# A change to a kernel

A Trainium2 kernel in raw Bass for eight cores. Each change is traced through the code before it is run; then its result is given, and at the end why.

## The inputs

From the reference program:

~~~python
D_MODEL = 2048
BATCH = 4
SEQ = 2048
DEPTH = 2
DEC_BATCH = 128
DEC_SEQ = 8
PAST_LEN = 16384
PAGE_SIZE = 128
D_POOL = D_MODEL // 4
D_SCONV = 3 * D_MODEL // 8
D_CCONV = D_MODEL - D_POOL - D_SCONV
POOL_WINDOWS = (2, 4, 8, 16)
N_POOL_GROUPS = len(POOL_WINDOWS)
POOL_GROUP = D_POOL // N_POOL_GROUPS
POOL_BUF = max(POOL_WINDOWS) - 1
SCONV_K = 3
CCONV_K = 31
FFN_CONV_K = 3
D_FF = 5632
D_IN = D_POOL + 3 * D_SCONV + 2 * D_CCONV
EPS = 1e-6
kernel_name = "hybrid_pool_shortconv_conformer_decoder_step"
def setup_inputs(seed: int = 0) -> dict:
    key = jax.random.key(seed)
    ks = jax.random.split(key, 24)
    f32 = jnp.float32
    nrm = lambda k, shape, s: jax.random.normal(k, shape, f32) * s
    return {
        "x_prompt": nrm(ks[0], (BATCH, SEQ, D_MODEL), 1.0),
        "x_sample": nrm(ks[1], (DEC_BATCH, DEC_SEQ, D_MODEL), 1.0),
        "state_pool": nrm(ks[2], (DEPTH, DEC_BATCH, POOL_BUF, D_POOL), 1.0),
        "state_sconv": nrm(ks[3], (DEPTH, DEC_BATCH, SCONV_K - 1, D_SCONV), 1.0),
        "state_cconv": nrm(ks[4], (DEPTH, DEC_BATCH, CCONV_K - 1, D_CCONV), 0.5),
        "state_ffn": nrm(ks[5], (DEPTH, DEC_BATCH, FFN_CONV_K - 1, 2 * D_FF), 1.0),
        "norm1_g": 1.0 + nrm(ks[6], (DEPTH, D_MODEL), 0.02),
        "w_in": nrm(ks[7], (DEPTH, D_MODEL, D_IN), D_MODEL ** -0.5),
        "pool_w": nrm(ks[8], (DEPTH, N_POOL_GROUPS, POOL_GROUP, POOL_GROUP), POOL_GROUP ** -0.5),
        "pool_scale": 1.0 + nrm(ks[9], (DEPTH, D_POOL), 0.02),
        "sconv_w": nrm(ks[10], (DEPTH, SCONV_K, D_SCONV), SCONV_K ** -0.5),
        "cconv_w": nrm(ks[11], (DEPTH, CCONV_K, D_CCONV), CCONV_K ** -0.5),
        "cconv_b": nrm(ks[12], (DEPTH, D_CCONV), 0.02),
        "cconv_norm_g": 1.0 + nrm(ks[13], (DEPTH, D_CCONV), 0.02),
        "w_out": nrm(ks[14], (DEPTH, D_MODEL, D_MODEL), D_MODEL ** -0.5),
        "norm2_g": 1.0 + nrm(ks[15], (DEPTH, D_MODEL), 0.02),
        "w_up": nrm(ks[16], (DEPTH, D_MODEL, 2 * D_FF), D_MODEL ** -0.5),
        "ffn_conv_w": nrm(ks[17], (DEPTH, FFN_CONV_K, 2 * D_FF), FFN_CONV_K ** -0.5),
        "w_down": nrm(ks[18], (DEPTH, D_FF, D_MODEL), D_FF ** -0.5),
        "final_norm_g": 1.0 + nrm(ks[19], (D_MODEL,), 0.02),
    }
~~~

## The kernel

This version passes the check below. Parts that the changes do not touch are left out, as marked.

~~~python
from contextlib import ExitStack
import numpy as np
import concourse.bass as bass
import concourse.mybir as mybir
from concourse.bass_utils import run_bass_kernel_spmd
F32 = mybir.dt.float32
BF16 = mybir.dt.bfloat16
AF = mybir.ActivationFunctionType
ALU = mybir.AluOpType
MUL, ADD, SUB = ALU.mult, ALU.add, ALU.subtract
AX = mybir.AxisListType
D = 2048
DEPTH = 2
SEQ = 2048
D_POOL, D_SC, D_CC = 512, 768, 768
D_FF = 5632
D_IN = 4352
HC = 586
EPS = 1e-6
NCORES = 8
NHALF = 11
NF = 44
UPS = [range(0, 20), range(20, 41)]
PLAIN = range(41, 44)
DOWNS = [[(0, 20), (20, 24)], [(0, 20), (20, 20)]]
GROUPS = [range(f, f + 4) for f in range(0, 20, 4)] + [PLAIN] + [range(f, f + 4) for f in range(20, 40, 4)] + [range(40, 41)]
WORKED = [*UPS[0], *PLAIN, *UPS[1]]
ENDING = WORKED[-1]
F_ROW, NF_ROW = 40, 4
NP = 1072
NS = 128
T = NP + NS
KEEP = 30
W = T - KEEP
LO_GLU, LO_SHORT, LO_POOL = (0, 30), (27, 30), (15, 30)
LO = 30
FIRST = 32
NY = NP - FIRST
# ... lines 39 to 41 left out
    def add(name, c):
        nonlocal n
        off[name] = n
        n += c
# ... lines 46 to 59 left out
VOFF, NVM, NV = _vec_layout()
def _pack_vecs(inp):
    v = np.zeros((DEPTH, 128, NV), np.float32)
    def put(l, name, arr):
        a = np.asarray(arr, np.float32).reshape(-1, 128).T
        v[l, :, VOFF[name]:VOFF[name] + a.shape[1]] = a
# ... lines 66 to 83 left out
    def __init__(self, sem, step, name, book):
        self.sem, self.step, self.name, self.book = sem, step, name, book
        self.n = 0
        self.seen = {}
    def hit(self, *key):
        self.n += self.step
        self.seen[key] = self.n
        return self.sem, self.step
    def at(self, *key):
        if self.book is None:
            return self.sem, self.step
        return self.sem, self.book[self.name][key]
    def last(self):
        return self.sem, self.n
def weight_ring(uses):
    place, holder, p = {}, {}, 0
    for key, nk, freed in uses:
        n = (nk + 7) // 8
        if p % NHALF + n > NHALF:
            p += NHALF - p % NHALF
        halves = [(p + j) % NHALF for j in range(n)]
        p += n
        place[key] = (halves[0], list(dict.fromkeys(holder[h] for h in halves if h in holder)))
        for h in halves:
            holder[h] = freed
    return place
_NC_CACHE = {}
def build_program():
    counted = _emit(bass.Bass("TRN2", target_bir_lowering=False), None)
    nc = bass.Bass("TRN2", target_bir_lowering=False)
    _emit(nc, counted)
    return nc
def _emit(nc, book):
    def din(name, shape):
        return nc.dram_tensor(name, list(shape), F32, kind="ExternalInput").ap()
    def dout(name, shape):
        return nc.dram_tensor(name, list(shape), F32, kind="ExternalOutput").ap()
    xin_d = din("xT", [16, 128, T])
    xres_d = nc.dram_tensor("xres", [16, 128, W], F32, kind="Internal").ap()
    uraw_d = nc.dram_tensor("uraw", [DEPTH, 2 * len(PLAIN), 128, W], F32, kind="Internal").ap()
# ... lines 124 to 143 left out
    def sb(name, shape, dt):
        return es.enter_context(nc.sbuf_tensor("sb_" + name, shape, dt))
# ... lines 146 to 152 left out
    R0 = sb("R0", [128, T], F32)
# ... lines 154 to 168 left out
    EW = 1206
    PW = 1425
    TB0, TB1 = 3 * EW, 3 * EW + T
    OX = TB1 + W
    ar = sb("ar", [128, OX + 784], F32)
    E = [ar[:, k * EW:(k + 1) * EW] for k in range(3)]
    tb0 = ar[:, TB0:TB0 + T]
    tb1 = ar[:, TB1:TB1 + W]
    PB = [ar[:, k * PW:(k + 1) * PW] for k in range(3)]
# ... lines 178 to 187 left out
    ps_all = es.enter_context(nc.psum_tensor("ps", [128, 4096], F32))
# ... lines 189 to 191 left out
    def sig(name, step=1):
        s = Sig(es.enter_context(nc.semaphore(name)), step, name, book)
        seen[name] = s.seen
        return s
    pe_done = sig("tensor_done")
    act_done = sig("scalar_done")
    dve_done = sig("vector_done")
# ... lines 199 to 202 left out
    x_in = [sig(f"x_landed{k}", 16) for k in range(16)]
# ... lines 204 to 221 left out
    def V(name, c=0, n=1):
        o = VOFF[name] + c
        return vecs[:, o:o + n]
    def slot(m):
        return mixR[:, m * W:(m + 1) * W] if m < 16 else hR[:, (m - 16) * W:(m - 15) * W]
    def act_slot(f):
        return slot(f if f < 20 else f - 20)
    def pair(k):
        return ps_all[:, 1024 * k:1024 * k + 1024]
    def two(ps):
        return ps.rearrange("p (b c) -> p b c", b=2)[:, :, 0:HC // 2]
    def by2(ap):
        return ap.rearrange("p (b c) -> p b c", b=2)
    def ccf(i):
        return mixF[:, i * W:(i + 1) * W]
    def vbf(i):
        return E[i % 2].bitcast(BF16)
    def cols(n):
        return [(c, min(512, n - c)) for c in range(0, n, 512)]
    def cols_at(n):
        return [(c0, c0, m) for c0, m in cols(n)]
    def thirds(n):
        return [(512 * b, b * (n // 3), n // 3) for b in range(3)]
    def spread(ps, n):
        return ps.rearrange("p (b c) -> p b c", b=3)[:, :, 0:n // 3]
    def by3(ap):
        return ap.rearrange("p (b c) -> p b c", b=3)
    def conv_start(kind, l):
        return (0, LO - 2 - LO_SHORT[l]) if kind == "s" and l == 0 else (FIRST - KEEP, 0)
    def windows(base, c0, n):
        first = base[:, c0:c0 + NS]
        return bass.AP(first.tensor, first.offset, [list(first.ap[0]), [16, n], [1, NS]])
    def tap_weights(i, t0, n):
        o = VOFF[("cw", t0)]
        return vecs[:, o:o + 6 * n].rearrange("p (t c) -> p t c", c=6)[:, :, i:i + 1].to_broadcast([128, n, NS])
    def tap_room(i):
        if i < 4:
            return mixF[:, 4 * W:6 * W], ((0, 16), (16, 31))
        first = 5 * W if i == 4 else 13 * W // 2
        return mixF[:, first:first + W], ((0, 8), (8, 16), (16, 24), (24, 31))
    NK = NP - LO
    VT_P, VS = 544, 574
    SHIFT_W = 1070
    S_OFF = [NP - lo for lo in LO_SHORT]
    FS_OFF = NK
    P_OFF, PS_OFF = 15, 15 + NK
    O1 = D_POOL
    O4 = D_POOL + 3 * D_SC
    KWIN = (2, 4, 8, 16)
    LAST = DEPTH - 1
# ... lines 272 to 283 left out
    def x_start(dc):
        return mixF[:, dc * T:(dc + 1) * T] if dc < 7 else hRF[:, (dc - 7) * T:(dc - 6) * T] if dc < 15 else mixF[:, 0:T]
    def x_tile(phase, dc):
        if phase[0] == "O":
            if dc < 4:
                return hRF[:, 8 * T - (dc + 1) * W:8 * T - dc * W]
            k = (dc + 5) % 14
            return bigF[:, k * W:(k + 1) * W]
        if phase == ("D", LAST, 1):
            return bigF[:, dc * W:(dc + 1) * W] if dc < 14 else E[dc - 14][:, 0:W]
        return xD[dc % 4]
    def w_wide(wd, l, k0, nk, pr):
        return wd[l, k0 * 128:(k0 + nk) * 128, pr * 256:pr * 256 + 256].rearrange("(kc p) c -> p kc c", p=128)
    def w_cols(wd, l, row0, nk, col0):
        return wd[l, row0:row0 + nk * 128, col0:col0 + 128].rearrange("(kc p) c -> p kc c", p=128)
    def down_blocks(l, part):
        n = DOWNS[l][part][1]
        return list(range(0, n, 4))
    def down_rows(l, part):
        n = DOWNS[l][part][1]
        return [*range(20), 21, 22, 23, 20] if n == 24 else list(range(n))
# ... lines 305 to 331 left out
    place = weight_ring([(key, nk, freed or key) for key, _, nk, freed in loads])
    def wq(l, f, side, kh):
        half = place[("W", l, f, side, kh)][0]
        return wr[:, half * 8:half * 8 + 8, :]
    def wide(half, n=8):
        return wr[:, half * 8:half * 8 + n, :].rearrange("p (a b) c -> p a (b c)", b=2)
    def flat(w):
        return w.rearrange("p a b -> p (a b)")
    def pairs_of(part, f):
        return (3, 2, 1) if (UPS[part][-1] - f) % 2 == 0 else (0, 1, 2)
    def group(f):
        return next(n for n, g in enumerate(GROUPS) if f in g)
    def states_of(ap, n):
        g = GROUPS[n]
        return ap.rearrange("p (a b c) -> p a b c", a=2, b=4)[:, :, g[0] % 4:g[-1] % 4 + 1, :]
    def worked_before(f):
        n = WORKED.index(f)
        return WORKED[n - 1] if n else None
    tile_of, bank_of = {}, {}
    def shifts(q, l, i):
        for j in (2 * q, 2 * q + 1):
            for s in range(4):
                yield slot(12 + j)[32 * s:32 * s + 32, 0:SHIFT_W], vbf(i)[32 * j:32 * j + 32, s:s + SHIFT_W], (l, i, j, s)
    @block.sync
    def _(sp):
        for dc in range(16):
            if dc in (3, 6):
                kind = "G" if dc == 3 else "A"
                sp.wait_ge(*w_in[place[(kind, 0, 0)][0]].at(kind, 0, 0))
            if dc == 15:
                sp.wait_ge(*act_done.at("h", 0, 0))
            sp.dma_start(out=x_start(dc), in_=xin_d[dc]).then_inc(*x_in[dc].hit("start"))
        def conv_state(l, i):
            if i < 2:
                sp.wait_ge(*dve_done.at("E", l))
            else:
                sp.wait_ge(*dve_done.at("taps", l, i - 2))
                sp.wait_ge(*cs_out[i % 2].at(l, i - 2))
            sp.dma_start(out=E[i % 2][:, VS + NS:VS + NS + 480], in_=stc_d[l, i]).then_inc(*cs_in[i % 2].hit(l, i))
        def short_state(l, i):
            if i < 2:
                sp.wait_ge(*dve_done.at("taps", l, 4 + i))
                sp.wait_ge(*cs_out[i].at(l, 4 + i))
            elif i == 2:
                sp.wait_ge(*dve_done.at("c3", "s", l, 0, 2, 1))
            else:
                sp.wait_ge(*dve_done.at("pd", l, pool_before[i]))
                sp.wait_ge(*ps_out.at(l, pool_before[i]))
            sp.dma_start(out=E[i % 2][:, S_OFF[l] + NS:S_OFF[l] + NS + 32], in_=sts_d[l, i]).then_inc(*ss_in[i % 2].hit(l, i))
        def pool_state(l, i, g):
            if g == 0:
                sp.wait_ge(*dve_done.at("pd", l, 1))
                sp.wait_ge(*ps_out.at(l, 1))
            else:
                sp.wait_ge(*dve_done.at("pz", l, i))
            sp.dma_start(out=PB[0][:, PS_OFF + NS:PS_OFF + NS + 240], in_=stp_d[l, g]).then_inc(*ps_in.hit(l, g))
        def ffn_states(l, n):
            if n >= 2:
                sp.wait_ge(*act_done.at("fst", l, GROUPS[n - 2][-1], 1))
            elif l > 0:
                sp.wait_ge(*act_done.at("fst", l - 1, GROUPS[n - 2][-1], 1))
            sp.dma_start(out=stX[n % 2], in_=stf_d[l, GROUPS[n][0] // 4].rearrange("p (a b) -> p a b", b=32)).then_inc(*fst_in[n % 2].hit(l, n))
        def raw_store(l, n):
            sp.wait_ge(*act_done.at("raw", l, PLAIN[n // 2], n % 2))
            sp.dma_start(out=uraw_d[l, n], in_=rawb[n % 4]).then_inc(*raw_out[n % 4].hit(l, n))
        def raw_load(l, n, side):
            before = worked_before(PLAIN[n])
            sp.wait_ge(*dve_done.at("c3", "f", l, (before, side), 2, 1))
            sp.wait_ge(*act_done.at("op", l, before, side))
            sp.wait_ge(*raw_out[(2 * n + side) % 4].at(l, 2 * n + side))
            sp.dma_start(out=E[side][:, 0:W], in_=uraw_d[l, 2 * n + side]).then_inc(*raw_in[side].hit(l, PLAIN[n]))
        def x_load(phase, dc):
            if phase == ("O", 0):
                src = xin_d[dc, :, LO:T]
            else:
                src = xres_d[dc]
                sp.wait_ge(*x_out[dc].last())
            sp.dma_start(out=x_tile(phase, dc), in_=src).then_inc(*x_in[dc].hit(*phase))
        def x_store(phase, dc):
            sp.wait_ge(*dve_done.at("ev", *phase, dc))
            sp.dma_start(out=xres_d[dc], in_=x_tile(phase, dc)).then_inc(*x_out[dc].hit(*phase))
        def x_stream(phase, norm):
            for dc in range(16):
                x_store(phase, dc)
# ... lines 416 to 418 left out
                elif 0 < dc < 13:
                    sp.wait_ge(*x_out[dc - 1].last())
                    if norm is not None:
                        sp.wait_ge(*act_done.at("h", norm, dc - 1))
                    x_load(phase, dc + 3)
                if phase[2:] == (0,) and dc in (2, 6):
                    for side in range(2):
                        raw_load(phase[1], dc // 4 + 1, side)
        for l in range(DEPTH):
# ... lines 428 to 432 left out
            for i in range(6):
# ... lines 434 to 436 left out
                for dst, src, key in shifts(0, l, i):
                    sp.dma_start(out=dst, in_=src).then_inc(*shifted[0].hit(*(key[:2] if key[2:] == (1, 3) else key)))
                if 0 < i < 5:
                    conv_state(l, i + 1)
            for i in range(6):
                short_state(l, i)
                if i == 0 and l > 0:
                    for dc in range(12, 16):
                        sp.wait_ge(*x_out[dc].last())
                for dc in range(2 * i, min(2 * i + 2, 9)):
                    x_load(("O", l), dc)
# ... lines 448 to 454 left out
            if l < LAST:
                sp.wait_ge(*dve_done.at("ev", "O", l, 0))
                sp.wait_ge(*act_done.at("Q", l, 0))
                sp.dma_start(out=vecs[:, 0:NVM], in_=vecs_d[l + 1, :, 0:NVM]).then_inc(*mvec_in[l + 1].hit("v"))
# ... lines 459 to 461 left out
            def states_out(n):
                sp.wait_ge(*act_done.at("op", l, GROUPS[n][-1], 1))
                sp.dma_start(out=states_of(o_ffn[l, GROUPS[n][0] // 4], n), in_=states_of(oS.rearrange("p a b -> p (a b)"), n)).then_inc(*fs_out.hit(l, n))
                if n + 2 < len(GROUPS):
                    ffn_states(l, n + 2)
# ... lines 467 to 474 left out
            for n in range(5, 11):
                states_out(n)
            if l < LAST:
                for dc in range(12, 16):
                    sp.wait_ge(*x_out[dc].last())
                for dc in range(4):
                    x_load(("D", l, 1), dc)
                states_out(11)
                x_stream(("D", l, 1), 2 * l + 2)
            else:
                states_out(11)
                sp.wait_ge(*pe_done.at("P4", l, ENDING))
                for dc in range(4):
                    x_load(("D", l, 1), dc)
                sp.wait_ge(*dve_done.at("slot", l, ENDING))
                for dc in range(4, 16):
                    sp.wait_ge(*dve_done.at("ev", "D", l, 1, dc - 4))
                    x_load(("D", l, 1), dc)
        sp.dma_start(out=gfin, in_=fng_d.broadcast_to([128, D])).then_inc(*fng_in.hit("fng"))
        for ti, (_c, n, dst, r0) in enumerate(rows_y):
            sp.wait_ge(*dve_done.at("y", ti))
            sp.dma_start(out=dst[r0:r0 + n, :], in_=ybuf[ti % 3][0:n, :]).then_inc(*y_out[ti % 3].hit(ti))
        for k in range(2):
            sp.wait_ge(*cs_out[k].at(LAST, 4 + k))
            sp.wait_ge(*ss_out[k].at(LAST, 4 + k))
        sp.wait_ge(*ps_out.at(LAST, 0))
        for s in (fs_out, *y_out):
            sp.wait_ge(*s.last())
    @block.gpsimd
    def _(pool):
        for n, (key, src, nk, _freed) in enumerate(loads):
            kind, l, i = key[:3]
            if 1 < n < 5:
                pool.wait_ge(*x_in[5 * n - 5].at("start"))
            if kind == "G" and i == 0 and l > 0:
                pool.wait_ge(*pe_done.at("Q", l - 1, 0))
            half, before = place[key]
            for ended in before:
                pool.wait_ge(*pe_done.at(*ended))
            dst = wide(half, nk) if kind in "OD" else wr[:, half * 8:half * 8 + nk, :]
            pool.dma_start(out=dst, in_=src).then_inc(*w_in[half].hit(*key))
            if kind == "A" and i == 1:
                pool.dma_start(out=poolw[:], in_=pool_w_d[l].rearrange("g c d -> c g d")).then_inc(*pw_in.hit(l))
            if key[:3] == ("D", LAST, 1) and key[3] > 3 and key[4] == 0:
                if key[3] == 4:
                    for dc in range(12, 16):
                        pool.wait_ge(*x_out[dc].at("D", LAST, 0))
                k = key[3] - 4
                r = (F_ROW + k) * 128
                pool.dma_start(out=wrow[:, k, :], in_=w_down_d[LAST, r:r + 128, :]).then_inc(*wrow_in.hit(k))
    @block.tensor
    def _(pe):
        held = [None] * 8
        turn = {"tile": 0, "bank": 0}
        def claim(banks, freed):
            for s, key in dict.fromkeys(held[b] for b in banks if held[b] is not None):
                pe.wait_ge(*s.at(*key))
            for b in banks:
                held[b] = freed
        def tile(user, freed):
            k = turn["tile"] % 2
            turn["tile"] += 1
            claim(range(3 * k, 3 * k + 3), freed)
            tile_of[user] = pAB[k]
            return pAB[k]
        def bank(user, freed):
            k = turn["bank"] % 2
            turn["bank"] += 1
            claim([6 + k], freed)
            bank_of[user] = pC[:, k * 512:k * 512 + 512]
            return bank_of[user]
        def between(user, freed):
            k = turn["tile"] % 2
            claim(range(3 * k, 3 * k + 3), freed)
            tile_of[user] = pAB[k]
            return pAB[k]
        def side_tile(user, side, freed):
            claim(range(4 * side, 4 * side + 3), freed)
            tile_of[user] = ps_all[:, 2048 * side:2048 * side + 1536]
            return tile_of[user]
        def proj(key, lo, gates=None, middle=None):
            half, _ = place[key]
            pe.wait_ge(*w_in[half].at(*key))
            ps = tile(key, (act_done, ("raw",) + key[1:]) if key[0] == "U" else (dve_done, ("ev",) + key))
            blocks = cols_at(T - lo) if key[0] == "A" else thirds(T - lo)
            src = hB if key[0] == "U" else hA[:, :, lo:T]
            for k in range(16):
                if gates is not None:
                    pe.wait_ge(*act_done.at(*gates, k))
                if k == 8 and middle is not None:
                    middle()
                for p0, c0, n in blocks:
                    ins = pe.matmul(ps[:, p0:p0 + n], lhsT=wr[:, half * 8 + k, :], rhs=src[:, k, c0:c0 + n], start=(k == 0), stop=(k == 15))
            ins.then_inc(*pe_done.hit(*key))
        def first_projections():
            tiles = []
            for kind in "GA":
                key = (kind, 0, 0)
                tiles.append((place[key][0], tile(key, (dve_done, ("ev",) + key)), thirds(T) if kind == "G" else cols_at(T)))
            for k in range(16):
                pe.wait_ge(*(dve_done if k % 2 else act_done).at("h", 0, k))
                for kind, (half, ps, blocks) in zip("GA", tiles):
                    if k == 0:
                        pe.wait_ge(*w_in[half].at(kind, 0, 0))
                    for p0, c0, n in blocks:
                        ins = pe.matmul(ps[:, p0:p0 + n], lhsT=wr[:, half * 8 + k, :], rhs=hA[:, k, c0:c0 + n], start=(k == 0), stop=(k == 15))
                    if k == 15:
                        ins.then_inc(*pe_done.hit(kind, 0, 0))
        def norm_sums(norm, after, lo):
            key = ("S", norm)
            width = (T - lo) // 3
            pe.wait_ge(*dve_done.at("n", norm, 15))
            turn["bank"] += turn["bank"] % 2
            b0, b1 = bank(key, (act_done, key)), bank(key, (act_done, key))
            spare = [tile_of[after][:, 512 * b + width:512 * b + 512] for b in range(2)]
            tile_of[key] = []
            c0 = 0
            for dst, m in ((b0, 512), (b1, 512), (spare[0], 512 - width), (spare[1], T - lo - 1536 + width)):
                ins = pe.matmul(dst[:, 0:m], lhsT=onesB[:], rhs=fin_n[:, c0:c0 + m], start=True, stop=True)
                tile_of[key].append((dst[:, 0:m], c0, m))
                c0 += m
            ins.then_inc(*pe_done.hit(*key))
        def conv31(l, i):
            ps = (between if i == 5 else tile)(("K", l, i), (act_done, ("K", l, i)))
            for s in shifted:
                pe.wait_ge(*s.at(l, i))
            pe.wait_ge(*dve_done.at("tapm", l, i))
            u0 = LO - KEEP
            blocks = [(0, 0, 348), (512, 348, 348), (1024, 696, NK - 696)]
            for q in range(8):
                for p0, c0, n in blocks:
                    for j in range(4):
                        u = u0 + 4 * q + c0
                        ins = pe.matmul(ps[32 * j:32 * j + 32, p0:p0 + n], lhsT=tapm[:, 4 * q + j, :], rhs=slot(12 + j)[:, u:u + n],
                                        start=(q == 0), stop=(q == 7))
            ins.then_inc(*pe_done.hit("K", l, i))
        def pool_product(l, g):
            pe.wait_ge(*dve_done.at("pd", l, g))
            ps = between(("Q", l, g), (act_done, ("Q", l, g)))
            for p0, c0, n in thirds(W):
                ins = pe.matmul(ps[:, p0:p0 + n], lhsT=poolw[:, g, :], rhs=slot(kslot[g])[:, c0:c0 + n], start=True, stop=True)
            ins.then_inc(*pe_done.hit("Q", l, g))
        def product(name, l, f, ps, lhsT, rhs, start):
            for k in range(8):
                for p0, c0 in ((0, 0), (512, HC // 2)):
                    ins = pe.matmul(ps[:, p0:p0 + HC // 2], lhsT=lhsT[:, k, :], rhs=rhs[:, k, c0:c0 + HC // 2],
                                    start=start and k == 0, stop=k == 7,
                                    skip_group_check=not start)
            ins.then_inc(*pe_done.hit(name, l, f))
        def landed(l, f, side, kh):
            key = ("W", l, f, side, kh)
            pe.wait_ge(*w_in[place[key][0]].at(*key))
        def summed(w):
            return w.rearrange("p (a b) -> p a b", a=8)
        def first_product(l, part, f):
            c, _, _ = pairs_of(part, f)
            landed(l, f, 0, 0)
            claim((2 * c, 2 * c + 1), (act_done, ("C12", l, f)))
            product("P1", l, f, pair(c), wq(l, f, 0, 0), B11, True)
# ... lines 634 to 646 left out
        def late_products(l, part, f):
            c, p7, _ = pairs_of(part, f)
            pe.wait_ge(*dve_done.at("S4", l, f))
            pe.wait_ge(*act_done.at("v", l, f))
            product("P3", l, f, pair(c), summed(S4), B22, False)
            landed(l, f, 1, 1)
            pe.wait_ge(*dve_done.at("C22", l, f))
            product("P4", l, f, pair(p7), wq(l, f, 1, 1), T4, False)
        def down(l, part, dc, steps, ps=None):
# ... lines 656 to 658 left out
                ps = side_tile(key, dc % 2, (dve_done, ("ev",) + key))
            order = down_rows(l, part)
            for n in steps:
                k = order[n]
                block = ("D", l, part, dc // 2, k // 4 * 4)
                if n % 4 == 0:
                    pe.wait_ge(*w_in[place[block][0]].at(*block))
                w = wide(place[block][0])[:, k % 4, dc % 2 * 128:dc % 2 * 128 + 128]
                if dc == 0:
# ... lines 668 to 677 left out
        for l in range(DEPTH):
# ... lines 679 to 689 left out
            def norm_sum():
                ps = between(("csum", l), (act_done, ("csum", l)))
                pe.wait_ge(*dve_done.at("csum", l, 5))
                for p0, c0, n in thirds(W):
                    ins = pe.matmul(ps[:, p0:p0 + n], lhsT=onesB[:], rhs=slot(15)[:, c0:c0 + n], start=True, stop=True)
                ins.then_inc(*pe_done.hit("csum", l))
# ... lines 696 to 710 left out
            for dc in range(16):
                key = ("O", l, dc)
                for c in range(4):
                    block = ("O", l, dc // 2, c)
                    pe.wait_ge(*w_in[place[block][0]].at(*block))
                ps = tile(key, (dve_done, ("ev",) + key))
                for j, k in enumerate(out_order):
                    w = wide(place[("O", l, dc // 2, k // 4)][0])[:, k % 4, dc % 2 * 128:dc % 2 * 128 + 128]
                    if dc == 0 and k in mix_gate:
                        s, ev = mix_gate[k]
                        pe.wait_ge(*s.at(*ev))
                    for p0, c0, n in thirds(W):
                        ins = pe.matmul(ps[:, p0:p0 + n], lhsT=w, rhs=slot(kslot[k])[:, c0:c0 + n],
# ... lines 724 to 750 left out
        for ti, (c0, n, _d, _r) in enumerate(rows_y):
            ps = pRow[ti % 2]
            claim(range(4 * (ti % 2), 4 * (ti % 2) + 4), (dve_done, ("y", ti)))
            for kc in range(16):
                if ti == 0 and kc == 15:
                    pe.wait_ge(*dve_done.at("ev", "D", LAST, 1, 15))
                pe.matmul(ps[0:n, kc * 128:kc * 128 + 128], lhsT=x_tile(("D", LAST, 1), kc)[:, c0:c0 + n], rhs=identF[:], is_transpose=True,
                          start=(kc % 4 == 0), stop=False)
# ... lines 759 to 768 left out
        def x_done(norm, c, gname, x, h, total):
            n = W if norm else T
            if c > 2:
                act.wait_ge(*dve_done.at("n", norm, c - 2))
            act.activation(out=(total if c == 0 else E[c % 2])[:, 0:n], in_=x[:, 0:n], func=AF.Square).then_inc(*act_done.hit("nsq", norm, c))
            if norm or c % 2 == 0:
                act.activation(out=h, in_=x[:, 0:n], func=AF.Copy, scale=V(gname, c)).then_inc(*act_done.hit("h", norm, c))
        def inverse_root(key, pieces, out, inv_n):
            act.wait_ge(*pe_done.at(*key))
            for src, dst in pieces:
                act.activation(out=dst, in_=src, func=AF.Ln, bias=epsT[:], scale=inv_n).then_inc(*act_done.hit(*key))
            act.wait_ge(*act_done.last())
            act.activation(out=out, in_=out, func=AF.Exp, scale=-0.5).then_inc(*act_done.hit("R", *key))
        def norm_root(norm, lo):
            inverse_root(("S", norm), [(src, R0[:, lo + c0:lo + c0 + n]) for src, c0, n in tile_of[("S", norm)]], R0[:, lo:T], 1.0 / D)
        def conv_state_out(l, i):
            act.wait_ge(*cs_in[i % 2].at(l, i))
            act.wait_ge(*dve_done.at("ev", "A", l, i))
            act.dma_start(out=o_cconv[l, i], in_=E[i % 2][:, VT_P:VS + 480]).then_inc(*cs_out[i % 2].hit(l, i))
        def short_state_out(l, i):
            act.wait_ge(*dve_done.at("ev", "H", l, i))
            act.dma_start(out=o_sconv[l, i], in_=E[i % 2][:, S_OFF[l] - 2:S_OFF[l] + 32]).then_inc(*ss_out[i % 2].hit(l, i))
        def pool_state_out(l, g):
            act.wait_ge(*ps_in.at(l, g))
            act.wait_ge(*dve_done.at("ev", "P", l, g))
            act.dma_start(out=o_pool[l, g], in_=PB[0][:, PS_OFF - 15:PS_OFF + 240]).then_inc(*ps_out.hit(l, g))
        def conv_out(l, i):
            act.wait_ge(*pe_done.at("K", l, i))
            c = LO - KEEP
            if i > 3:
                act.wait_ge(*dve_done.at("taps", l, i - 1))
            ps = tile_of[("K", l, i)]
            act.activation(out=ccf(i)[:, 0:696].rearrange("p (b c) -> p b c", b=2), in_=ps[:, 0:1024].rearrange("p (b c) -> p b c", b=2)[:, :, 0:348],
                           func=AF.Identity, bias=V("cb", i)).then_inc(*act_done.hit())
            act.activation(out=ccf(i)[:, 696:NK], in_=ps[:, 1024:1024 + NK - 696], func=AF.Identity, bias=V("cb", i)).then_inc(*act_done.hit("K", l, i))
        def conv_square(l, i):
            c = LO - KEEP
            act.wait_ge(*act_done.at("K", l, i))
            act.wait_ge(*dve_done.at("taps", l, i))
            if i > 1:
                act.wait_ge(*dve_done.at("csum", l, i - 1))
            act.activation(out=(tb1 if i == 0 else E[2])[:, c:W], in_=ccf(i)[:, c:W], func=AF.Square).then_inc(*act_done.hit("csq", l, i))
        def norm_out(l, i):
            c = LO - KEEP
            act.wait_ge(*dve_done.at("cn", l, i))
            act.activation(out=slot(2 * i)[:, c:W], in_=ccf(i)[:, c:W], func=AF.Silu).then_inc(*act_done.hit("cn", l, i))
        def pool_out(l, g):
            act.wait_ge(*pe_done.at("Q", l, g))
            act.activation(out=by3(slot(kslot[g])), in_=spread(tile_of[("Q", l, g)], W), func=AF.Copy, scale=V("psc", g)).then_inc(*act_done.hit("Q", l, g))
        def first_tap(l, i, kind, dst, ext, s_off, ready, wname, ci):
            act.wait_ge(*dve_done.at(*ready))
            lo, e0 = conv_start(kind, l)
            act.activation(out=dst[:, lo:NK], in_=ext[:, e0:e0 + NK - lo], func=AF.Copy, scale=V((wname, 0), ci)).then_inc(*act_done.hit("t0", kind, l, i, 0))
            if kind == "s":
                act.wait_ge(*ss_in[i % 2].at(l, i))
            act.activation(out=dst[:, NK:W], in_=ext[:, s_off + 32:s_off + 32 + NS], func=AF.Copy, scale=V((wname, 0), ci)).then_inc(*act_done.hit("t0", kind, l, i, 1))
        def quarter(name, l, f, ps, dst):
            act.activation(out=by2(dst), in_=two(ps), func=AF.Copy).then_inc(*act_done.hit(name, l, f))
        def first_sums(l, part, f):
            act.wait_ge(*pe_done.at("P1", l, f))
            if f > UPS[part][0]:
                act.wait_ge(*dve_done.at("C11", l, f - 1))
            quarter("s1", l, f, pair(pairs_of(part, f)[0]), s1)
        def second_sums(l, part, f):
            act.wait_ge(*pe_done.at("P6", l, f))
            if f > UPS[part][0]:
                act.wait_ge(*dve_done.at("C21", l, f - 1))
            quarter("u2", l, f, pair(pairs_of(part, f)[0]), u2)
        def third_sums(l, part, f):
            act.wait_ge(*pe_done.at("P5", l, f))
            if f > UPS[part][0]:
                act.wait_ge(*dve_done.at("C22", l, f - 1))
            quarter("v", l, f, pair(pairs_of(part, f)[0]), vv)
        def last_quarter(l, part, f):
            act.wait_ge(*pe_done.at("P3", l, f))
            act.wait_ge(*dve_done.at("C11", l, f))
            quarter("C12", l, f, pair(pairs_of(part, f)[0]), E[0][:, W - HC:W])
        def old_state(l, f, side):
            ch = side * 4 + f % 4
            n = group(f)
            act.wait_ge(*fst_in[n % 2].at(l, n))
            before = worked_before(f)
            if before is not None:
                act.wait_ge(*dve_done.at("c3", "f", l, (before, side), 2, 1))
            act.activation(out=E[side][:, FS_OFF + NS:FS_OFF + NS + 32], in_=stX[n % 2][:, ch, :], func=AF.Copy).then_inc(*act_done.hit("fst", l, f, side))
        def new_state(l, f, side):
            n = group(f)
            if f == GROUPS[n][0] and side == 0:
                if n:
                    act.wait_ge(*fs_out.at(l, n - 1))
                elif l > 0:
                    act.wait_ge(*fs_out.at(l - 1, len(GROUPS) - 1))
            act.activation(out=oS[:, side * 4 + f % 4, :], in_=E[side][:, FS_OFF - 2:FS_OFF + 32], func=AF.Copy).then_inc(*act_done.hit("op", l, f, side))
        def ffn_tap(l, f, side):
            before = worked_before(f)
            if before is not None:
                act.wait_ge(*dve_done.at("slot", l, before))
            else:
                act.wait_ge(*raw_out[2 + side].at(l, 2 + side))
            if f not in PLAIN and side == 0:
                act.wait_ge(*act_done.at("C12", l, f))
            ready = ("ev", "U", l, f, side) if f in PLAIN else ("C21" if side else "C11", l, f)
            act.wait_ge(*act_done.at("fst", l, f, side))
            first_tap(l, (f, side), "f", (tb0, tb1)[side], E[side], FS_OFF, ready, "fw", side * NF + f)
            new_state(l, f, side)
        def silu(l, f):
            act.wait_ge(*dve_done.at("c3", "f", l, (f, 0), 2, 1))
            act.activation(out=tb0[:, 2:W], in_=tb0[:, 2:W], func=AF.Silu).then_inc(*act_done.hit("silu", l, f))
# ... lines 877 to 990 left out
    def _(v):
        def conv3(dst, kind, l, i, ext, s_off, wname, ci):
            lo, e0 = conv_start(kind, l)
            parts = ((lo, NK - lo, [e0, e0 + 1, e0 + 2]), (NK, NS, [s_off + 32, s_off + 16, s_off]))
            for t in (1, 2):
                for part, (d0, dn, at) in enumerate(parts):
                    d = dst[:, d0:d0 + dn]
                    if t == 1:
                        v.wait_ge(*act_done.at("t0", kind, l, i, part))
                    else:
                        v.wait_ge(*dve_done.at("c3", kind, l, i, 1, part))
                    v.scalar_tensor_tensor(out=d, in0=ext[:, at[t]:at[t] + dn], scalar=V((wname, t), ci), in1=d,
                                           op0=MUL, op1=ADD).then_inc(*dve_done.hit("c3", kind, l, i, t, part))
            v.wait_ge(*dve_done.last())
        def x_add(phase, dc, norm=None):
            key = (*phase, dc)
            x = x_tile(phase, dc)
            v.wait_ge(*pe_done.at(*key))
            v.wait_ge(*x_in[dc].at(*phase))
            v.tensor_tensor(out=by3(x), in0=spread(tile_of[key], W), in1=by3(x), op=ADD).then_inc(*dve_done.hit("ev", *key))
            if norm is not None and dc > 1:
                square_add(norm, dc - 1, tb1[:, 0:W])
            if norm is not None and dc == 15:
                square_add(norm, dc, tb1[:, 0:W])
        def square_add(norm, dc, total):
            n = W if norm else T
            v.wait_ge(*act_done.at("nsq", norm, dc))
            if dc > 1:
                v.wait_ge(*dve_done.at("n", norm, dc - 1))
            v.tensor_tensor(out=fin_n[:, 0:n] if dc == 15 else total, in0=total, in1=E[dc % 2][:, 0:n], op=ADD).then_inc(*dve_done.hit("n", norm, dc))
        def normalised(l):
            for dst, k0, c0, stored in ((B11, 0, 0, range(4, 12)), (B21, 8, 0, (12, 13)), (B22, 8, W - HC, (14, 15)), (T1, 0, W - HC, ())):
                for dc in stored:
                    v.wait_ge(*x_out[dc].at("O", l))
                for k in range(0, 8, 2):
                    r = R0[:, LO + c0:LO + c0 + HC].unsqueeze(1).to_broadcast([128, 2, HC])
                    v.tensor_tensor(out=dst[:, k:k + 2, :], in0=hB[:, k0 + k:k0 + k + 2, c0:c0 + HC], in1=r, op=MUL).then_inc(*dve_done.hit())
            for name, dst, a, b in (("T3", T3, B22, T1), ("T1", T1, T1, B11), ("T2", T2, B22, T1), ("T", T4, B21, T2)):
                for k in (0, 4):
                    v.wait_ge(*dve_done.last())
                    ins = v.tensor_tensor(out=dst[:, k:k + 4, :], in0=a[:, k:k + 4, :], in1=b[:, k:k + 4, :], op=SUB)
                    ins.then_inc(*(dve_done.hit("T", l) if name == "T" and k else dve_done.hit()))
        def weight_sums(l, f):
            w11, w12, w21, w22 = (flat(wq(l, f, side, kh)) for side in range(2) for kh in range(2))
            for side, kh in ((0, 0), (1, 0), (1, 1)):
                key = ("W", l, f, side, kh)
                v.wait_ge(*w_in[place[key][0]].at(*key))
            before = f - 1 if f else None
            if before is not None:
# ... lines 1040 to 1044 left out
            key = ("W", l, f, 0, 1)
            v.wait_ge(*w_in[place[key][0]].at(*key))
            if before is not None:
                v.wait_ge(*pe_done.at("P3", l, before))
            v.wait_ge(*dve_done.at("S2", l, f))
            v.tensor_tensor(out=S4, in0=w12, in1=S2, op=SUB).then_inc(*dve_done.hit("S4", l, f))
        def free_rows(l, f, side):
            before = worked_before(f)
            if before is not None:
                v.wait_ge(*act_done.at("op", l, before, side))
                v.wait_ge(*dve_done.at("c3", "f", l, (before, side), 2, 1))
            else:
                v.wait_ge(*raw_out[side].at(l, 4 + side))
        def quarter11(l, part, f):
            free_rows(l, f, 0)
            v.wait_ge(*pe_done.at("P2", l, f))
            v.wait_ge(*act_done.at("s1", l, f))
            v.tensor_tensor(out=by2(E[0][:, 0:HC]), in0=two(pair(pairs_of(part, f)[2])), in1=by2(s1), op=ADD).then_inc(*dve_done.hit("C11", l, f))
        def quarter22(l, part, f):
            free_rows(l, f, 1)
            v.wait_ge(*act_done.at("v", l, f))
            v.tensor_tensor(out=by2(E[1][:, W - HC:W]), in0=two(pair(pairs_of(part, f)[1])), in1=by2(vv), op=ADD).then_inc(*dve_done.hit("C22", l, f))
        def quarter21(l, part, f):
            v.wait_ge(*pe_done.at("P4", l, f))
            v.wait_ge(*dve_done.at("C22", l, f))
            v.tensor_tensor(out=by2(E[1][:, 0:HC]), in0=two(pair(pairs_of(part, f)[1])), in1=by2(u2), op=ADD).then_inc(*dve_done.hit("C21", l, f))
        def ffn_conv(l, f, side):
            conv3((tb0, tb1)[side], "f", l, (f, side), E[side], FS_OFF, "fw", side * NF + f)
        def gated(l, f):
            v.wait_ge(*act_done.at("silu", l, f))
            if f == UPS[1][0]:
                v.wait_ge(*pe_done.at("D", l, 0, 15))
            v.tensor_tensor(out=act_slot(f)[:, 2:W], in0=tb0[:, 2:W], in1=tb1[:, 2:W], op=MUL).then_inc(*dve_done.hit("slot", l, f))
        v.memset(onesB[:], 1.0).then_inc(*dve_done.hit("ones"))
        v.memset(epsT[:], EPS).then_inc(*dve_done.hit("eps"))
        v.wait_ge(*mvec_in[0].at("v"))
        for dc in range(1, 16):
            if dc % 2:
                v.wait_ge(*x_in[dc].at("start"))
                v.tensor_scalar(out=hA[:, dc, :], in0=x_start(dc), scalar1=V("n1g", dc), scalar2=None, op0=MUL).then_inc(*dve_done.hit("h", 0, dc))
            square_add(0, dc, tb0[:, 0:T])
        v.wait_ge(*cst_in.at("cst"))
        for l in range(DEPTH):
            lg, ls, lp = LO_GLU[l], LO_SHORT[l], LO_POOL[l]
            def tap_matrices(i):
                if i > 0:
                    v.wait_ge(*pe_done.at("K", l, i - 1))
                v.tensor_tensor(out=tapm, in0=mask32.unsqueeze(1).to_broadcast([128, 32, 32]),
                                in1=V("wq", i * 32, 32).unsqueeze(2).to_broadcast([128, 32, 32]), op=MUL).then_inc(*dve_done.hit("tapm", l, i))
            def taps(i, part):
                room, parts = tap_room(i)
# ... lines 1096 to 1099 left out
                if part == 0:
                    v.wait_ge(*cs_in[i % 2].at(l, i))
                    if i == 5:
                        v.wait_ge(*pe_done.at("K", l, 5))
                v.wait_ge(*dve_done.last())
                v.tensor_tensor(out=prod, in0=windows(E[i % 2], VS + t0 * 16, n), in1=tap_weights(i, t0, n), op=MUL).then_inc(*dve_done.hit())
                v.wait_ge(*dve_done.last())
                if part == 0:
                    v.tensor_reduce(out=dst, in_=prod.rearrange("p t n -> p n t"), op=ADD, axis=AX.X).then_inc(*dve_done.hit())
                else:
                    room0 = max(b - a for a, b in parts) * NS
                    add = room[:, room0:room0 + NS]
                    v.tensor_reduce(out=add, in_=prod.rearrange("p t n -> p n t"), op=ADD, axis=AX.X).then_inc(*dve_done.hit())
                    v.wait_ge(*dve_done.last())
                    bias = V("cb", i) if part == 1 else 0.0
                    v.scalar_tensor_tensor(out=dst, in0=dst, scalar=bias, in1=add, op0=ADD, op1=ADD).then_inc(
                        *dve_done.hit("taps", l, i) if part == len(parts) - 1 else dve_done.hit())
            def conv_sum(i):
                v.wait_ge(*act_done.at("csq", l, i))
                v.wait_ge(*dve_done.last())
                v.tensor_tensor(out=slot(15) if i == 5 else tb1, in0=tb1, in1=E[2][:, 0:W], op=ADD).then_inc(*dve_done.hit("csum", l, i))
            def norm_in(i):
                if i == 0:
                    v.wait_ge(*act_done.at("R", "csum", l))
                v.scalar_tensor_tensor(out=ccf(i), in0=ccf(i), scalar=V("cg", i), in1=tb1, op0=MUL, op1=MUL).then_inc(*dve_done.hit("cn", l, i))
            def pool_mix(g):
                v.wait_ge(*pe_done.at("P", l, g))
                if g == 0:
                    v.wait_ge(*ps_out.at(l, 1))
                v.wait_ge(*dve_done.last())
                E0, E1, E2 = PB
                n = T - lp
                first = P_OFF + W - n
                v.tensor_tensor(out=by3(E0[:, first:first + n]), in0=spread(tile_of[("P", l, g)], n), in1=by3(R0[:, lp:T]), op=MUL).then_inc(*dve_done.hit("ev", "P", l, g))
                v.wait_ge(*ps_in.at(l, g))
                cur, sh, step = E0, 1, 0
                while sh < KWIN[g]:
                    nxt = (E1, E2)[step % 2]
                    m = 368 - (2 * sh - 1) * 16
                    v.wait_ge(*dve_done.last())
                    v.tensor_tensor(out=nxt[:, sh:PS_OFF], in0=cur[:, sh:PS_OFF], in1=cur[:, 0:PS_OFF - sh], op=ADD).then_inc(*dve_done.hit())
                    v.tensor_tensor(out=nxt[:, PS_OFF:PS_OFF + m], in0=cur[:, PS_OFF:PS_OFF + m],
                                    in1=cur[:, PS_OFF + sh * 16:PS_OFF + sh * 16 + m], op=ADD).then_inc(*dve_done.hit())
                    cur, sh, step = nxt, sh * 2, step + 1
                d = slot(kslot[g])
                v.wait_ge(*dve_done.last())
                v.scalar_tensor_tensor(out=d, in0=cur[:, P_OFF:P_OFF + W], scalar=1.0 / KWIN[g], in1=E0[:, P_OFF:P_OFF + W], op0=MUL, op1=SUB).then_inc(*dve_done.hit())
                p0 = P_OFF + FIRST - LO
                v.tensor_tensor(out=f16b, in0=cur[:, p0:p0 + 16], in1=cnt[:, g, :], op=MUL).then_inc(*dve_done.hit())
                v.wait_ge(*dve_done.last())
                v.tensor_tensor(out=d[:, FIRST - LO:FIRST - LO + 16], in0=f16b, in1=E0[:, p0:p0 + 16], op=SUB).then_inc(*dve_done.hit("pd", l, g))
            v.wait_ge(*dve_done.last())
            for k in range(2):
                v.memset(E[k][:, 0:16], 0.0).then_inc(*dve_done.hit())
                v.memset(E[k][:, 536:537], 0.0).then_inc(*dve_done.hit("E", l))
            v.wait_ge(*act_done.at("R", "S", 2 * l))
            if l > 0:
                v.memset(R0[:, LO:FIRST], 0.0).then_inc(*dve_done.hit())
            for i in range(6):
                n = T - lg
                v.wait_ge(*pe_done.at("G", l, i))
                v.wait_ge(*dve_done.last())
                v.tensor_tensor(out=by3(tb0[:, 0:n]), in0=spread(tile_of[("G", l, i)], n), in1=by3(R0[:, lg:T]), op=MUL).then_inc(*dve_done.hit("ev", "G", l, i))
                if i > 0:
                    parts = len(tap_room(i - 1)[1])
                    tap_matrices(i - 1)
                    for part in range(parts // 2):
                        taps(i - 1, part)
                v.wait_ge(*act_done.at("sg", l, i))
                v.tensor_tensor(out=tb0[:, 0:n], in0=tb0[:, 0:n], in1=R0[:, lg:T], op=MUL).then_inc(*dve_done.hit())
                v.wait_ge(*dve_done.last())
                v.wait_ge(*pe_done.at("A", l, i))
                if i > 1:
                    v.wait_ge(*cs_out[i % 2].at(l, i - 2))
                ps = tile_of[("A", l, i)]
                Eb = E[i % 2]
                v.tensor_tensor(out=vbf(i)[:, lg:NP], in0=ps[:, 0:NP - lg], in1=tb0[:, 0:NP - lg], op=MUL).then_inc(*dve_done.hit("v", l, i))
                t0 = NP - 30 - lg
                v.tensor_tensor(out=Eb[:, VT_P:VT_P + n - t0], in0=ps[:, t0:n], in1=tb0[:, t0:n], op=MUL).then_inc(*dve_done.hit("ev", "A", l, i))
                if i > 0:
                    for part in range(parts // 2, parts):
                        taps(i - 1, part)
                if i > 2:
                    conv_sum(i - 2)
            for i in range(6):
                Eb = E[i % 2]
                v.wait_ge(*pe_done.at("C", l, i))
                v.wait_ge(*dve_done.last())
                n = T - ls
                v.tensor_tensor(out=by3(tb0[:, 0:n]), in0=spread(tile_of[("C", l, i)], n), in1=by3(R0[:, ls:T]), op=MUL).then_inc(*dve_done.hit("ev", "C", l, i))
                v.wait_ge(*dve_done.last())
                v.tensor_tensor(out=tb0[:, 0:n], in0=tb0[:, 0:n], in1=R0[:, ls:T], op=MUL).then_inc(*dve_done.hit())
                if i == 0:
                    tap_matrices(5)
                    conv_sum(4)
                v.wait_ge(*dve_done.last())
                v.wait_ge(*pe_done.at("H", l, i))
                if i == 0:
# ... lines 1198 to 1202 left out
                if i > 1:
                    v.wait_ge(*ss_out[i % 2].at(l, i - 2))
                v.tensor_tensor(out=by3(Eb[:, 0:n]), in0=spread(tile_of[("H", l, i)], n), in1=by3(tb0[:, 0:n]), op=MUL).then_inc(*dve_done.hit("ev", "H", l, i))
                if i == 1:
                    conv_sum(5)
                conv3(tb0, "s", l, i, Eb, S_OFF[l], "sw", i)
                v.tensor_tensor(out=tb0[:, 0:W], in0=tb0[:, 0:W], in1=R0[:, LO:T], op=MUL).then_inc(*dve_done.hit())
                if i == 0:
                    taps(5, 0)
                    taps(5, 1)
                if i == 3:
                    v.wait_ge(*act_done.at("cn", l, 5))
                v.wait_ge(*dve_done.last())
                v.wait_ge(*pe_done.at("B", l, i))
                v.tensor_tensor(out=by3(slot(kslot[4 + i])), in0=spread(tile_of[("B", l, i)], W), in1=by3(tb0[:, 0:W]), op=MUL).then_inc(*dve_done.hit("ev", "B", l, i))
                if i == 0:
                    taps(5, 2)
# ... lines 1220 to 1223 left out
                if i in pool_after:
                    v.wait_ge(*ss_out[i % 2].at(l, i))
                    v.wait_ge(*dve_done.last())
                    for k in range(3):
                        v.memset(PB[k][:, 0:16], 0.0).then_inc(*dve_done.hit("pz", l, i))
# ... lines 1229 to 1236 left out
            if l == 0:
                v.tensor_tensor(out=R0[:, LO:FIRST], in0=R0[:, LO:FIRST], in1=first2, op=MUL).then_inc(*dve_done.hit("R0", l))
            else:
                v.memset(R0[:, LO:FIRST], 0.0).then_inc(*dve_done.hit("R0", l))
            v.wait_ge(*dve_done.last())
            normalised(l)
            weight_sums(l, 0)
            for part, units in enumerate(UPS):
# ... lines 1245 to 1259 left out
                for dc in range(16):
# ... lines 1261 to 1263 left out
                    if part == 0 and dc % 4 < 2 and dc // 4 < len(PLAIN):
                        f, side = PLAIN[dc // 4], dc % 4
                        v.wait_ge(*raw_in[side].at(l, f))
                        v.tensor_tensor(out=E[side][:, 0:W], in0=E[side][:, 0:W], in1=R0[:, LO:T], op=MUL).then_inc(*dve_done.hit("ev", "U", l, f, side))
                        ffn_conv(l, f, side)
                        if side:
                            gated(l, f)
        v.wait_ge(*fng_in.at("fng"))
        for ti, (_c, n, _d, _r) in enumerate(rows_y):
            v.wait_ge(*act_done.at("yr", ti))
            v.scalar_tensor_tensor(out=ybuf[ti % 3][0:n, :], in0=pRow[ti % 2][0:n, :], scalar=ystat[0:n, ti:ti + 1], in1=gfin[0:n, :],
                                   op0=MUL, op1=MUL).then_inc(*dve_done.hit("y", ti))
    es.close()
    return seen
def _jmajor(a):
    return np.ascontiguousarray(np.transpose(a[:, ::-1], (1, 0, 2))).reshape(a.shape[1] * a.shape[0], a.shape[2])
def _columns(a):
    return np.ascontiguousarray(a.T).reshape(a.shape[1] // 128, 128, a.shape[0])
def _rows(a):
    return a.reshape(a.shape[0] * 128, a.shape[2]).T
def _by_feature(a):
    return np.ascontiguousarray(a.reshape(32, 2, 11, 4, 128).transpose(2, 4, 1, 3, 0)).reshape(11, 128, 256)
def _by_row(a):
    return a.reshape(11, 128, 2, 4, 34).transpose(4, 2, 0, 3, 1).reshape(34, 2 * D_FF)
def _unjmajor(a, R):
    return np.ascontiguousarray(np.transpose(a.reshape(R, 16, a.shape[-1])[::-1], (1, 0, 2)))
def kernel(**inp):
# ... lines 1291 to 1297 left out
    for c in range(NCORES):
# ... lines 1299 to 1310 left out
        cst[:, 64:96] = np.tile(np.eye(32, dtype=np.float32), (4, 1))
# ... lines 1312 to 1330 left out
    R = res.results
    B = 4
# ... lines 1333 to 1364 left out
~~~

## The check

Each version is built for the chip and then run in the instruction-level simulator with its race detector on. The run must end, and the outputs must be finite and agree with the reference within bounds. A version can fail by a data race, a semaphore race, a deadlock, NaN or inf, wrong values, a read of memory that it has not written, or a refusal by the build. The simulator fills memory that was never written with NaN and refuses most reads of bytes that still belong to an earlier tile.

## Change 1, to the kernel above

~~~diff
--- before.py
+++ after.py
@@ -505,7 +505,7 @@
         for n, (key, src, nk, _freed) in enumerate(loads):
             kind, l, i = key[:3]
             if 1 < n < 5:
-                pool.wait_ge(*x_in[5 * n - 5].at("start"))
+                pool.wait_ge(*x_in[(13, 15, 15)[n - 2]].at("start"))
             if kind == "G" and i == 0 and l > 0:
                 pool.wait_ge(*pe_done.at("Q", l - 1, 0))
             half, before = place[key]
@@ -570,7 +570,7 @@
             tiles = []
             for kind in "GA":
                 key = (kind, 0, 0)
-                tiles.append((place[key][0], tile(key, (dve_done, ("ev",) + key)), thirds(T) if kind == "G" else cols_at(T)))
+                tiles.append((place[key][0], tile(key, (dve_done, ("raw" if kind == "G" else "ev",) + key)), thirds(T) if kind == "G" else cols_at(T)))
             for k in range(16):
                 pe.wait_ge(*(dve_done if k % 2 else act_done).at("h", 0, k))
                 for kind, (half, ps, blocks) in zip("GA", tiles):
@@ -1152,6 +1152,10 @@
             for k in range(2):
                 v.memset(E[k][:, 0:16], 0.0).then_inc(*dve_done.hit())
                 v.memset(E[k][:, 536:537], 0.0).then_inc(*dve_done.hit("E", l))
+            if l == 0:
+                v.wait_ge(*pe_done.at("G", 0, 0))
+                v.wait_ge(*dve_done.last())
+                v.tensor_copy(out=by3(tb0), in_=spread(tile_of[("G", 0, 0)], T)).then_inc(*dve_done.hit("raw", "G", 0, 0))
             v.wait_ge(*act_done.at("R", "S", 2 * l))
             if l > 0:
                 v.memset(R0[:, LO:FIRST], 0.0).then_inc(*dve_done.hit())
@@ -1159,7 +1163,10 @@
                 n = T - lg
                 v.wait_ge(*pe_done.at("G", l, i))
                 v.wait_ge(*dve_done.last())
-                v.tensor_tensor(out=by3(tb0[:, 0:n]), in0=spread(tile_of[("G", l, i)], n), in1=by3(R0[:, lg:T]), op=MUL).then_inc(*dve_done.hit("ev", "G", l, i))
+                if l == 0 and i == 0:
+                    v.tensor_tensor(out=tb0, in0=tb0, in1=R0[:], op=MUL).then_inc(*dve_done.hit("ev", "G", l, i))
+                else:
+                    v.tensor_tensor(out=by3(tb0[:, 0:n]), in0=spread(tile_of[("G", l, i)], n), in1=by3(R0[:, lg:T]), op=MUL).then_inc(*dve_done.hit("ev", "G", l, i))
                 if i > 0:
                     parts = len(tap_room(i - 1)[1])
                     tap_matrices(i - 1)
~~~

### Trace

**Step 1. The diff, hunk by hunk.**
- Pool loads: for `n` = 2, 3, 4 the wait moves from `x_in[5]`, `x_in[10]`, `x_in[15]` to `x_in[13]`, `x_in[15]`, `x_in[15]`.
- `first_projections`: the release key of the G tile becomes `(dve_done, ("raw","G",0,0))`; the A tile keeps `ev`.
- Vector, layer 0: an added `tensor_copy` takes the G tile out of PSUM into `tb0`, after `pe_done` of `("G",0,0)` and before the wait on `("R","S",0)`.
- Vector, `l == 0 and i == 0`: the multiply by `R0` now works in place on `tb0` instead of reading PSUM.

**Step 2. The Pool waits. Can they close a cycle?**
The SP loop stalls at `dc in (3, 6)` on `w_in` of G and A, and at `dc == 15` on `act_done.at("h", 0, 0)`. The G and A loads carry no such wait if they are numbers 0 and 1; the list `loads` is left out. The old code already had load 4 wait on `x_in[15]`, and SP needs only G and A before that, so delaying load 2 to `x_in[13]` and load 3 to `x_in[15]` adds no edge back into SP's start loop. The value is 16, the first hit on each semaphore. The next increment of `x_in[13]` or `x_in[15]` is the `("O", 0)` load inside `x_stream`, which needs projections that need these weights. Nothing arises here.

**Step 3. The new key.**
`dve_done.hit("raw","G",0,0)` is issued once, so the first pass records it and `at` finds it in the second. The scalar `("raw", ...)` keys belong to `act_done`, another book entry. `tile_of[("G",0,0)]` is set by the tensor block, which is emitted before the vector block. The name resolves.

**Step 4. The bytes of `tb0`.**
`tb0` is 1200 columns of `ar`, fp32. Before the copy it holds the running sum of squares: `square_add(0, dc, tb0[:, 0:T])`. The trip `dc == 15` reads it and writes `fin_n[:, 0:n]`. The added `v.wait_ge(*dve_done.last())` covers that read. Does anyone else still need the sum? `norm_sums` uses `rhs=fin_n`, so no. The scalar engine's write of `tb0` (`c == 0`) precedes through `nsq`. The copy is fp32, PSUM to SBUF, 3 × 400 on both sides: `by3(tb0)` and `spread(ps, 1200)`. Those are legal operands for the vector engine.

The in-place multiply follows `act_done.at("R","S",0)` and, at `i == 0`, `v.wait_ge(*dve_done.last())`, which covers the copy. Then `ev` is hit as before. Here `lg` is `LO_GLU[0]` = 0, so `n` = 1200 and the shapes agree. The values are right.

**Step 5. Who else uses the banks of the G tile?**
The first `tile` call has `k` = 0 and claims banks 0 to 2; A has `k` = 1 and takes banks 3 to 5. G is laid out by `thirds(1200)`: columns 0-400, 512-912, 1024-1424. That leaves 400-512, 912-1024 and 1424-1536 spare.

`norm_sums` uses spares: `spare = [tile_of[after][:, 512 * b + width:512 * b + 512] for b in range(2)]`. For norm 0, T is 1200. With `lo` = 0, `width` = 400, and the four pieces are 512 + 512 + 112 + 64 = 1200, which matches T. The call itself is in a left-out part. Which tile can `after` be? A(0,0) is laid out with `cols_at(T)`, which fills banks 3 and 4 entirely; writing its spares would destroy A's columns. Any third projection would have had to claim tile 0, which in the passing version was freed only by `("ev","G",0,0)`, itself waiting on `("R","S",0)`, the result of these very sums. So the only tile that can serve is G(0,0): banks 0 and 1.

**Step 6. Is the copy ordered with the sums' matmuls?**
Tensor side: after `("G",0,0)` is hit at `k == 15`, the A matmuls of `k == 15` follow, then `norm_sums` with `pe.wait_ge(*dve_done.at("n", norm, 15))`. In vector program order `n,0,15` comes before the memsets and before the copy, so that count can be reached with the copy not yet started. The `bank` claims concern banks 6 and 7. `norm_sums` does not claim the spare banks.

Vector side: the copy waits for `pe_done.at("G", 0, 0)`, its own `dve_done.last()`, and nothing else. `("S", 0)` is a later count on `pe_done`.

Thus the copy reads banks 0, 1, 2 on all 128 partitions while the tensor engine may write bank 0 columns 400-512 and bank 1 columns 912-976. The bytes are disjoint. The Trainium skill's PSUM page says a tensor write and a vector read in one bank and quadrant at the same time collide even at disjoint columns, and the hardware does not arbitrate. Before the change the read of this tile came after `act_done.at("R", "S", 0)`, hence after the `S` matmuls and the Ln reads. That order is lost for the copy. The interval is short too: both sides are released near the same moment, by the end of G and by `n,0,15`.

**Step 7. The scalar engine in the same banks.**
`norm_root` reads the pieces of `tile_of[("S", 0)]` by Ln, including the two spares in banks 0 and 1, after `pe_done.at("S", 0)`. Nothing waits for `raw` there. A vector read and a scalar read in one bank collide also.

**Step 8. The next user of tile 0.**
The next ordinary `tile` call has `k` = 0 and now waits for `("raw","G",0,0)` only. Could it write banks 0 and 1 while Ln still reads the spares? The old release `ev` implied `R` and so the end of the Ln reads; `raw` implies neither. With G(0,1) as that user, its 400 columns per bank avoid the spare bytes, but the banks are shared, and the printed `proj` adds only the wait on `w_in`. The late Pool loads may delay it in time, yet that is not an edge to Ln. This is another unordered pair, resting partly on left-out call order.

**Step 9. Weighing.**
Values, names, shapes and waits for progress hold. The early evacuation drops the edge through `("R","S",0)`, which kept vector, tensor and scalar accesses to banks 0 and 1 apart. Met first is the copy against the sums' matmuls, then the copy or the next projection against Ln. The remaining doubt is whether the left-out tensor lines hold an unseen wait; the diff adds none for `raw`. The forecast is a data race by PSUM bank conflict.

Verdict before the run: it fails with a data race (chance of passing: 13 in 100).

### Result

The version failed with a data race.

~~~text
PsumBankConflict: PSUM bank conflict (core 0): DVE READ(ps) and the earlier PE WRITE(ps) both use PSUM bank 0, partitions 0-31, and nothing orders them: the earlier instruction is PE instruction #99 and engine DVE is only synchronized with PE instructions through #93.
Prior Instruction I-2300 :  PE Matmult out=[dt.float32@ps_set+400:[[4096, 128], [1, 112]]] in=[dt.bfloat16@sb_ar_set+5848:[[13544, 128], [1, 112]], dt.bfloat16@sb_onesB_set:[[128, 128], [1, 128]]] start_tensor_calc=True stop_tensor_calc=True tile_size=(128, 128) tile_position=(0, 0) 
Current Instruction I-28063 : DVE TensorCopy out=[dt.float32@sb_ar_set+3618:[[6772, 128], [1, 1200]]] in=[dt.float32@ps_set:[[4096, 128], [512, 3], [1, 400]]]  update:S[vector_done]++1
~~~

## Trying a fix

Step 6 found this fault: DVE, synchronized through PE #93, copies `ps` while PE #99 writes 112 columns at `ps_set+400`, bank 0. Waiting for `act_done` ("S", 0) orders matmuls and Ln reads first, which also mends steps 7 and 8; a PE wait for `raw` leaves step 8 open.

~~~diff
--- before.py
+++ after.py
@@ -1155,4 +1155,5 @@
             if l == 0:
                 v.wait_ge(*pe_done.at("G", 0, 0))
+                v.wait_ge(*act_done.at("S", 0))
                 v.wait_ge(*dve_done.last())
                 v.tensor_copy(out=by3(tb0), in_=spread(tile_of[("G", 0, 0)], T)).then_inc(*dve_done.hit("raw", "G", 0, 0))
~~~

The key is hit once per Ln piece, so its recorded count is the last one, and Ln follows the sums' matmuls. The copy, and through `raw` the next user of banks 0 to 2, then come after both. Ln needs nothing from the copy, so no cycle is seen; the old `ev` release waited for more. The copy stays ahead of the wait for `R`. What remains is a fault in left-out lines that the first conflict hid. Chance of passing: 90 in 100.

The patched version passed the check.

The pass confirms the order that the patch adds: all sums and Ln reads come before the copy. It does not test the change's Pool hunk alone, and the patched version was not run on a chip. The patch cures the fault. It gives up the overlap of the copy with the sums and Ln, and keeps that with the Exp. A wait for `raw` in `norm_sums` would also need the next claim to wait for Ln.

## Why change 1 failed

The rule is bank × quadrant: the Trainium skill's PSUM page says that accesses at disjoint columns still collide and that colliding reads may return wrong data. On a chip the run would end with an error, and the copy could read wrong values, if the accesses overlap (not run). Before the change `act_done.at("R", "S", 2 * l)` stood ahead of vector's read of G's tile.

The trace in hindsight. The forecast was right. Step 6 decided it, on the address that step 5 worked out. Step 8 is inexact: the printed `proj` also waits for `act_done.at(*gates, k)` where a call passes `gates`, and the calls are left out. Step 5 rested on an inference, since the call of `norm_sums` is left out; the message settles that `after` is G's tile. Step 7's copy against Ln and step 8's next user against the Ln reads were not reported. In the patched version both are ordered, because the copy waits for the last Ln piece and `raw` follows the copy.

To carry over. When a PSUM tile is evacuated earlier than before, list every other use of its banks in the same quadrants, spare columns included, and check that each is still ordered with the new read and with the tile's next user once the old wait is gone.
